# A change to a kernel

A Trainium2 kernel in raw Bass. Each change is traced through the code before it is run; then its result is given, and at the end why.

## The inputs

From the reference program:

~~~python
D_MODEL = 1024
BATCH = 1
SEQ = 256
DEPTH = 1
DEC_BATCH = 1
DEC_SEQ = 64
PAST_LEN = 256
CHUNK = 64
QBLOCK = 128
RMS_EPS = 1e-6
SSM_GROUPS = 32
SSM_GROUP_CH = 16
SSM_WIDTH = SSM_GROUPS * SSM_GROUP_CH
SSM_STATE = 64
DT_MIN = 0.001
DT_MAX = 0.1
MLA_HEADS = 8
QK_NOPE = 64
QK_ROPE = 32
QK_HEAD = QK_NOPE + QK_ROPE
V_HEAD = 64
Q_LORA = 384
KV_LORA = 256
ROPE_BASE = 10000.0
MLA_WIDTH = MLA_HEADS * V_HEAD
MEM_TOKENS = 256
MEM_HEADS = 4
MEM_HEAD = 128
MEM_WIDTH = MEM_HEADS * MEM_HEAD
N_BRANCHES = 3
IN_WIDTH = SSM_WIDTH + Q_LORA + KV_LORA + QK_ROPE + MEM_WIDTH + N_BRANCHES * D_MODEL
N_EXPERT_GROUPS = 4
EXPERTS_PER_GROUP = 8
N_EXPERTS = N_EXPERT_GROUPS * EXPERTS_PER_GROUP
TOP_K_IN_GROUP = 2
EXPERT_FF = 256
kernel_name = "hybrid_s5_mla_memxattn_hiermoe_stream_step"
~~~

The reference program's inputs, by name, type and shape:

~~~text
x_prompt: float32 [1, 256, 1024]
x_sample: float32 [1, 64, 1024]
cache_mla_ckv: float32 [1, 1, 256, 256]
cache_mla_kpe: float32 [1, 1, 256, 32]
cache_ssm_re: float32 [1, 1, 32, 64]
cache_ssm_im: float32 [1, 1, 32, 64]
cache_mem_k: float32 [1, 1, 256, 4, 128]
cache_mem_v: float32 [1, 1, 256, 4, 128]
mem_prompt: float32 [1, 256, 1024]
g_attn: float32 [1, 1024]
w_in: float32 [1, 1024, 4768]
ssm_a_re: float32 [1, 32, 64]
ssm_a_im: float32 [1, 32, 64]
ssm_log_dt: float32 [1, 32]
ssm_b_re: float32 [1, 32, 64, 16]
ssm_b_im: float32 [1, 32, 64, 16]
ssm_c_re: float32 [1, 32, 16, 64]
ssm_c_im: float32 [1, 32, 16, 64]
ssm_d: float32 [1, 512]
w_glu: float32 [1, 512, 2048]
g_qlat: float32 [1, 384]
w_uq: float32 [1, 384, 768]
g_kvlat: float32 [1, 256]
w_ukv: float32 [1, 256, 1024]
g_qn: float32 [1, 96]
g_kn: float32 [1, 96]
w_o_mla: float32 [1, 512, 1024]
g_mem: float32 [1, 1024]
w_mem_kv: float32 [1, 1024, 1024]
g_mqn: float32 [1, 128]
g_mkn: float32 [1, 128]
w_o_mem: float32 [1, 512, 1024]
w_out: float32 [1, 1024, 1024]
g_ffn: float32 [1, 1024]
w_rg: float32 [1, 1024, 4]
b_rg: float32 [1, 4]
w_re: float32 [1, 1024, 32]
b_re: float32 [1, 4, 8]
w_e1: float32 [1, 32, 1024, 256]
w_e3: float32 [1, 32, 1024, 256]
w_e2: float32 [1, 32, 256, 1024]
~~~

## The kernel

This version passes the check below. Parts that the changes do not touch are left out, as marked.

~~~python
import math
from contextlib import ExitStack
import numpy as np
import concourse.bass as bass
from concourse import mybir
F32 = mybir.dt.float32
I32 = mybir.dt.int32
ALU = mybir.AluOpType
ACT = mybir.ActivationFunctionType
AX = mybir.AxisListType
D = 1024
KD = D // 128
SEQ, DEC, PAST, MEMT = 256, 64, 256, 256
TOK = SEQ + DEC
TILES = [(0, 128), (128, 128), (256, 64)]
NT = len(TILES)
# ... lines 17 to 26 left out
NG, EPG = 4, 8
NE, FF = NG * EPG, 256
B = 32
PAIRS, TEAM = NE // 2, 128 // B
TEAMS = NE // TEAM
NJ = (TOK - 1) // B
NOV = (2 * TOK - NE) // B
NBLK = NE + NOV
# ... lines 35 to 43 left out
def layout(parts):
    at, out = 0, {}
    for name, n in parts:
        out[name] = (at, at + n)
# ... lines 48 to 54 stand in the diff
    def put(name, value):
        a, b = CONST[name] if name in CONST else [NCONST + x for x in EARLY[name]]
        c[:, a:b] = np.asarray(value, np.float32).reshape(128, b - a)
    p = np.arange(128)
    put("ident", np.eye(128))
    put("upper", p[:, None] < p[None, :])
    put("ones", np.ones((128, 128)))
    inv = (10000.0 ** (-np.arange(ROPE // 2, dtype=np.float32) / (ROPE // 2))).astype(np.float32)
    rope = np.zeros((128, 3, 2, ROPE), np.float32)
    for n in range(3):
        ang = (p + 128 * n).astype(np.float32)[:, None] * inv[None, :]
        rope[:, n, 0] = np.concatenate([np.cos(ang), np.cos(ang)], 1)
        rope[:, n, 1] = np.concatenate([-np.sin(ang), np.sin(ang)], 1)
    put("rope", rope)
    chunk = p[:, None] // 64
    put("mask0", np.where(p[None, :] // 64 <= chunk, 0, NEG))
    put("mask1", np.where(np.arange(256)[None, :] // 64 <= 2 + chunk, 0, NEG))
    put("iota", np.tile(np.arange(128), (128, 1)))
    put("sel_b", np.stack([p // ST == 0, p // ST == 1], 1))
    even = (p // CH) % 2 == 0
# ... lines 75 to 81 stand in the diff
SLOT_OF = [n % 3 for n in range(len(CHUNKS))]
def groups_of(name):
    return OGROUPS if name.startswith("out") else DGROUPS
def over_d(name, kt, per_tile, slots):
    CHUNKS.extend((f"{name}{g}", kt, per_tile * nd) for g, (d0, nd) in enumerate(groups_of(name)))
# ... lines 87 to 96 left out
CHUNK_NO = {c[0]: n for n, c in enumerate(CHUNKS)}
# ... lines 98 to 102 left out
KQ_UNITS = [("k", j, half) for j in range(5) for half in (0, 1)] + [("q", t, half) for t in range(NT) for half in (0, 1)]
# ... lines 104 to 123 left out
def middle():
# ... lines 125 to 128 left out
    def put(*step):
        nonlocal spent, turn
        out.append(step)
        spent += WORK.get(step[0], 0.5)
        if later:
            out.append(later.pop(0))
        if started and turn < GP and spent >= turn * PACE and not any(x[0].startswith("turn") for x in later):
            start_turn()
# ... lines 137 to 146 left out
        for _ in range(n):
# ... lines 148 to 214 left out
    for t in whole:
        put("mla", "OT", t)
# ... lines 217 to 223 left out
    put("last_y")
    gelu_of(3)
    fill(1)
    put("finals")
    fill(KD)
    for d in range(KD):
        put("outB", d)
    out.extend(later)
# ... lines 232 to 238 stand in the diff
NOT_UNITS = ("turn_in", "turn_scan", "turn_back", "norm_qm", "norm_mk", "norm_kq", "norm_ql", "norm_ck",
             "z0", "z1", "z2", "z3", "last_y", "finals", "s5_sin")
def emptier(unit):
    if unit[0] in ("mem", "mla"):
        return {"S": "act", "PT": "act", "O": "dve", "OT": "act"}[unit[1]]
    return "dve" if unit[0].startswith("out") else "act"
def units_in_order():
    out = [(("xT", t, g), "act") for t in range(NT) for g in range(2)]
    out += [(("u", m), "act") for m in range(4)] + [("par", "act")]
# ... lines 248 to 278 left out
NORM_HEADS = {"x": 1, "m": 1, "ql": 1, "ck": 1, "qm": MH, "mk": MH, "kq": 4, "f": 1}
def norm_rows(key):
# ... lines 281 to 283 left out
    if kind == "kq":
        what, j, _ = KQ_UNITS[n]
        return KEYS[j][1] if what == "k" else TILES[j][1]
    return TILES[n][1]
class Steps:
    def __init__(self, eng, own):
        self.eng, self.own, self.count = eng, own, {}
    def mark(self, ins, sem=None, by=1):
        sem = self.own if sem is None else sem
        ins.then_inc(sem, by)
        self.count[sem] = self.count.get(sem, 0) + by
        return sem, self.count[sem]
    def after(self, *marks):
        for sem, n in marks:
            self.eng.wait_ge(sem, n)
def build(nc, a, o, scratch):
    ctx = ExitStack()
    with ctx:
        def sem(name):
            return ctx.enter_context(nc.semaphore(name))
        def size(shape, dt=F32):
            return -(-mybir.dt.size(dt) * int(np.prod(shape[1:])) // 32) * 32
        def place(at, *tensors):
            out = []
            for name, shape, *dt in tensors:
                out.append(nc.alloc_sbuf_tensor_at(name, shape, dt[0] if dt else F32, offset=at))
                at += size(shape, *dt)
            return out, at
        at0 = 16512
        (X0,), at1 = place(at0, ("X0", [128, NT, D]))
        (qT,), _ = place(at0, ("qT", [128, H, TOK]))
# ... lines 315 to 323 stand in the diff
        (gateB,), _ = place(at4, ("gateB", [128, KD, TOK]))
        (h2,), _ = place(at4, ("h2", [128, NT, D]))
        (qlat, ckv), at6 = place(at5, ("qlat", [128, NT, QL]), ("ckv", [128, 5, KVL + ROPE]))
        (gateA,), _ = place(at5, ("gateA", [128, KD, TOK]))
        (h2T,), _ = place(at5, ("h2T", [128, KD, TOK]))
# ... lines 329 to 348 stand in the diff
        (mkT, qmT), _ = place(at8 + 22528, ("mkT", [128, 2, MH, MEMT]), ("qmT", [128, MH, TOK]))
        (ckT, qlT, V, kT), _ = place(at8, ("ckT", [128, 2, 576]), ("qlT", [128, 3, TOK]), ("V", [128, 5, 512]), ("kT", [128, H, 576]))
        (braw, bpad, craw, cpad), _ = place(at9, ("braw", [128, 2, GP, CH]), ("bpad", [128, 2, GP, 2, CH]), ("craw", [128, 2, 4, ST]),
                                            ("cpad", [128, 2, 4, 2, ST]))
        (P, PT, O), at10 = place(at9, ("P", [128, 2, 512]), ("PT", [128, 2, 512]), ("O", [128, NT, 512]))
        (early,), at11 = place(at10, ("early", [128, NEARLY]))
        (cosT, sinT, wB, wC, rotA, rotB, rotC, hS), at12 = place(
            at11, ("cosT", [128, GP, WIN]), ("sinT", [128, GP, WIN]), ("wB", [128, 2, 4, 128]), ("wC", [128, 2, 4, 128]),
            ("rotA", [128, 2, TOK]), ("rotB", [128, 2, TOK]), ("rotC", [128, 2, TOK]), ("hS", [128, 2, 2, TOK]))
        (finrow,), _ = place(at11, ("finrow", [GP, 4, 128]))
        (hT, oTmem, oTmla), at13 = place(at12, ("hT", [128, KD, TOK]), ("oTmem", [128, 4, TOK]), ("oTmla", [128, 4, TOK]))
        (gsmall,), _ = place(at12 + size(hT.shape) + size(oTmem.shape), ("gsmall", [128, QL + KVL + 2 * QK + 2 * MD]))
        late = max(at13, at8 + 4 * 16384 + 5 * 8192)
        (uT, gelu, mtmp, mergedT, *W), at14 = place(late, ("uT", [128, 4, TOK]), ("gelu", [128, 2, TOK]), ("mtmp", [128, 2, TOK]),
                                                    ("mergedT", [128, KD, TOK]), *[(f"W{i}", [128, WSLOT]) for i in range(WSLOTS)])
        gsig = gelu
        (s5raw, dtraw), _ = place(late + 10240, ("s5raw", [GP, 5, 128]), ("dtraw", [GP, 2]))
        E13, E2 = [None] * UPS, [None] * DOWNS
        at = at8
        for kind, n in (("up", 0), ("up", 1), ("down", 0), ("down", 1), ("up", 2), ("up", 3), ("down", 2), ("down", 3), ("down", 4)):
            if kind == "up":
                (E13[n],), at = place(at, (f"E13_{n}", [128, 2, KD, FF]))
            else:
                (E2[n],), at = place(at, (f"E2_{n}", [128, 2, D]))
        (E2[5], E13[4], E13[5], E13[6]), at15 = place(late, ("E2_5", [128, 2, D]), *[(f"E13_{n}", [128, 2, KD, FF]) for n in (4, 5, 6)])
        PS = ctx.enter_context(nc.psum_tensor("PS", [128, 8, 512], F32))
        BU, YB = 5, 7
        def const(name, rows_=128):
            x, y = CONST[name] if name in CONST else EARLY[name]
            return (cst if name in CONST else early)[0:rows_, x:y]
        ident = const("ident")
        rope = const("rope").rearrange("p (n c d) -> p n c d", n=3, c=2)
# ... lines 381 to 383 left out
        g_qn, g_kn = gsmall[:, o1:o1 + QK], gsmall[:, o1 + QK:o1 + 2 * QK]
        g_mq, g_mk = gsmall[:, o1 + 2 * QK:o1 + 2 * QK + MD], gsmall[:, o1 + 2 * QK + MD:]
        names = """x0_loaded x1_loaded x2_loaded x_again gattn_loaded params_loaded const_loaded early_loaded gains_loaded mem_loaded s5_loaded cache_loaded
            gffn_loaded router_loaded psum_full emptied_act emptied_dve sums_ready rstd_ready h_ready mem_ready
# ... lines 388 to 396 stand in the diff
        up_loaded = [sem(f"up_loaded{i}") for i in range(UPS)]
        down_loaded = [sem(f"down_loaded{i}") for i in range(DOWNS)]
        def bank(key):
            return PS[:, UNIT_NO[key] % RING, :]
        def emptied_at(n):
            who = UNITS[n][1]
            return s["emptied_" + who], sum(1 for _, w in UNITS[:n + 1] if w == who)
        def chunk(name, kt, cols):
            return W[SLOT_OF[CHUNK_NO[name]]][:, 0:kt * cols].rearrange("p (k n) -> p k n", k=kt)
        def chunk_view(name):
            _, kt, cols = CHUNKS[CHUNK_NO[name]]
            return chunk(name, kt, cols)
        def chunk_source(name):
# ... lines 410 to 412 left out
            cols = CHUNKS[CHUNK_NO[name]][2]
            first = {"u0": C_U, "u1": C_U + 256, "ql": C_QL, "kv": C_KV, "qm0": C_QM, "qm1": C_QM + 256}
            if name in first:
                return [(dst, w_in[:, :, first[name]:first[name] + cols])]
# ... lines 417 to 446 left out
        def _(sp):
# ... lines 448 to 509 left out
            sp.wait_ge(s["psum_full"], UNIT_NO["mla", "S", len(MLA_UNITS) - 1] + 1)
# ... lines 511 to 552 left out
            for p in range(PAIRS):
                sp.wait_ge(s["ab_full"], p + 1)
# ... lines 555 to 561 left out
            sp.wait_ge(s["ov_ready"], 2)
            blocks = sp.value_load(ovi[0:1, NOV:NOV + 1], min_val=0, max_val=NOV)
            with sp.Fori(0, NOV) as i:
                with sp.If(i < blocks):
                    e = sp.value_load(ovi[0:1, bass.ds(i, 1)], min_val=0, max_val=NE - 1)
                    sp.wait_ge(s["ov_done"], i + 1)
                    for n in range(2):
                        sp.dma_start(E13[0][:, n, :, :], e13_src[n][:, bass.ds(e, 1), :, :].rearrange("p e k n -> p (e k) n"))\
                            .then_inc(s["ov_w"], 16)
                    sp.dma_start(E2[0][:], e2_src[:, bass.ds(e, 1), :, :].rearrange("p e k n -> p (e k) n")).then_inc(s["ov_w"], 16)
            sp.wait_ge(s["ov_done"], blocks + 1)
            for n, (t, cs) in enumerate(SUMS):
                f, rows_ = TILES[t]
                sp.wait_ge(s["sum_added"], ADDS * (TEAMS - 1) + min(n + len(cs), ADDS))
# ... lines 576 to 580 left out
        def _(pe):
            mm = nc.tensor.matmul
# ... lines 583 to 676 left out
            def attention(kind, units, step, m):
# ... lines 678 to 688 left out
                    _, t, h0, nh = units[m]
# ... lines 690 to 795 left out
            def route(t):
# ... lines 797 to 806 left out
                token_major(("route", t), wr, 0, NG + NE, h2T, f, n, KD)
            for t, (f, n) in enumerate(TILES):
                for g, (d0, nd) in enumerate(DGROUPS):
# ... lines 810 to 813 left out
            pe.wait_ge(s["onehot_ready"], 1)
            out = begin("rank")
            both = Ek[:, 2]
            mm(out[:, 0:NE * NT], const("upper"), both.rearrange("p t e -> p (t e)"), start=True, stop=False)
            mm(out[:, NE * NT:NE * NT + NE], const("ones", DEC), both[0:DEC, NT - 1, :], start=False, stop=False)
            for t in range(NT - 1):
                ins = mm(out[:, NE * (t + 1):NE * (NT + 1)], const("ones"), both[:, t:t + 1, :].broadcast_to([128, NT - t, NE]),
                         start=False, stop=(t == NT - 2))
# ... lines 822 to 845 stand in the diff
                pe.wait_ge(s["xt_ready"], 2 * (p // 2) + 1)
                if p >= 2:
                    pe.wait_ge(s["hid_ready"], p - 1)
                for k in range(KD):
                    if k == 4:
                        pe.wait_ge(s["xt_ready"], 2 * (p // 2) + 2)
                    ins = up_products(k, [(2 * p + n) % UPS for n in range(2)], 64 * (p % 2), p % 2)
                ins.then_inc(s["ab_full"], 1)
            def up_products(k, slots, place_, par):
                for n, slot in enumerate(slots):
                    for j in range(2):
                        r = 64 * n + B * j
                        ins = mm(PS[r:r + B, 2 + par, 0:FF], xT[:, k, place_ + B * n:place_ + B * n + B],
                                 E13[slot][:, :, k, 128 * j:128 * j + 128], start=(k == 0), stop=(k == KD - 1))
                return ins
# ... lines 861 to 871 stand in the diff
                pe.wait_ge(s["ht_ready"], p + 1)
                if p > 0:
                    pe.wait_ge(s["y_dve"], p)
                    pe.wait_ge(s["y_act"], p)
                down_products([(2 * p + n) % DOWNS for n in range(2)], p % 2).then_inc(s["y_mm"], 1)
            def down_products(slots, par):
                for j in range(2):
                    for c in range(2):
                        for n, slot in enumerate(slots):
                            r = 64 * c + B * n
                            ins = mm(PS[r:r + B, 5, :], hidT[:, par, 64 * n + B * j:64 * n + B * j + B],
                                     E2[slot][:, j, 512 * c:512 * c + 512], start=(j == 0), stop=(j == 1))
                return ins
            def sum_products(n, places):
                t, cs = SUMS[n % len(SUMS)]
# ... lines 887 to 893 stand in the diff
                    m = len(SUMS) * g + n
                    if n == 0:
# ... lines 896 to 918 stand in the diff
            pe.wait_ge(s["ov_ready"], 2)
# ... lines 920 to 928 stand in the diff
                        ins = up_products(k, [0], 0, 0)
                    ins.then_inc(s["ov_ab"], 1)
                    pe.wait_ge(s["ov_hid"], i + 1)
# ... lines 932 to 938 stand in the diff
                            pe.wait_ge(s["ov_added"], ADDS * i + added_by(n - 2))
                        sum_products(n, B).then_inc(s["ov_sum_full"], 1)
        @block.scalar
        def _(act):
            st = Steps(act, s["act_step"])
            fn = nc.scalar.activation
            junk_at = [None] * 4
            def full(key):
                act.wait_ge(s["psum_full"], UNIT_NO[key] + 1)
                return bank(key)
            def empty(dst, src, func=ACT.Copy, **kw):
                return st.mark(fn(dst, src, func, **kw), s["emptied_act"])
            def sumsq(key, srcs, *after):
                n = norm_rows(key)
                st.after(*after)
                for h, src in enumerate(srcs):
# ... lines 955 to 1001 left out
            def s5_functions():
                act.wait_ge(s["s5_scaled"], 1)
                fn(s5tmp[:, 2, :], s5tmp[:, 0, :], ACT.Exp).then_inc(s["s5_mag_ready"], 1)
                act.wait_ge(s["s5_reduced"], 1)
                fn(s5tmp[:, 5, :], s5tmp[:, 4, :], ACT.Sin).then_inc(s["s5_sin_ready"], 1)
                fn(s5tmp[:, 6, :], s5tmp[:, 4, :], ACT.Sin, scale=0.5).then_inc(s["s5_sin_ready"], 1)
# ... lines 1008 to 1014 left out
            def attention(kind, units, step, m):
# ... lines 1016 to 1020 left out
                _, t, h0, nh = units[m]
# ... lines 1022 to 1073 left out
            def y_squared(t):
# ... lines 1075 to 1077 left out
                fn(gelu[:, t % 2, :], uT[:, t, :], ACT.Square).then_inc(s["y_square"], 1)
            def y_tanh(t):
                act.wait_ge(s["y_inner"], t + 1)
                fn(gelu[:, t % 2, :], gelu[:, t % 2, :], ACT.Tanh, scale=math.sqrt(2 / math.pi)).then_inc(s["y_tanh"], 1)
            run = {"mkT": memory_keys, "qmT": memory_queries, "qlT": query_latents, "ckT": key_latents, "kq": latents_up,
                   "kqT": heads_transposed, "s5_sin": s5_functions, "s5T": s5_operand, "finals": last_states, "z0": y_squared, "z2": y_tanh}
            for kind, *which in MIDDLE:
# ... lines 1085 to 1088 left out
                elif kind.startswith("gate"):
                    if (kind, which[0]) == ("gateA", 0):
                        act.wait_ge(s["stored"], 16 * 10)
                    dst = {"A": gateA, "B": gateB, "C": mergedT}[kind[-1]]
                    empty(dst[:, which[0], :], full((kind, which[0]))[:, 0:TOK], ACT.Tanh, scale=0.5)
                elif kind in CHUNK_NO:
                    projection(kind, *which)
            for d in range(KD):
                src = full(("glug", d))
                if d >= 2:
                    act.wait_ge(*emptied_at(UNIT_NO["gluv", d - 2]))
                empty(gsig[:, d % 2, :], src[:, 0:TOK], ACT.Tanh, scale=0.5)
            for t, (f, n) in enumerate(TILES):
                act.wait_ge(*emptied_at(UNIT_NO["wout", 2, t]))
                sumsq(("f", t), [X[0:n, t, :]])
                for g in range(2):
                    empty(h2T[:, 4 * g:4 * g + 4, f:f + n], full(("h2T", t, g))[:, 0:4 * n].rearrange("p (k n) -> p k n", k=4))
            act.wait_ge(s["logits_in"], 1)
# ... lines 1107 to 1118 stand in the diff
                if p >= 2:
                    act.wait_ge(s["ht_full"], p - 1)
                fn(hid[:, par, :], PS[:, 2 + par, 0:128], ACT.Tanh, scale=0.5).then_inc(s["tanh_ready"], 1)
            def y_copy(p):
                act.wait_ge(s["y_mm"], p + 1)
# ... lines 1124 to 1146 stand in the diff
        def _(dve):
            st = Steps(dve, s["dve_step"])
            V_ = nc.vector
            def full(key):
                dve.wait_ge(s["psum_full"], UNIT_NO[key] + 1)
                return bank(key)
            def link(ins, sem_=None):
                st.after(st.mark(ins, sem_))
# ... lines 1155 to 1157 left out
            def scaled_rows(dst, src, r, gain, ready):
                V_.scalar_tensor_tensor(dst, src, r, gain, ALU.mult, ALU.mult).then_inc(ready, 1)
            def scaled_heads(rows_, key, heads, gain, ready):
                n = norm_rows(key)
                r = norm(key)
                for h in range(heads):
                    ins = V_.scalar_tensor_tensor(rows_[:, h, :], rows_[:, h, :], r[:, h:h + 1], gain[0:n], ALU.mult, ALU.mult)
# ... lines 1165 to 1251 left out
            def attention(kind, units, step, m):
# ... lines 1253 to 1255 left out
                _, t, h0, nh = units[m]
# ... lines 1257 to 1290 left out
            def gated(kind, d):
# ... lines 1292 to 1367 left out
            V_.tensor_tensor(ex4[:, 0], lg[:, :, 0:NG], r8[:, 0, :, 0:1].broadcast_to([128, NT, NG]), ALU.subtract)\
                .then_inc(s["logits_in"], 1)
            st.after((s["dve_step"], st.count[s["dve_step"]]))
            link(V_.tensor_copy(rs[:, 0, :], i8[:, 0, :, 0]))
            link(V_.tensor_tensor(ex4[:, 2], const("iota")[:, None, 0:NG].broadcast_to([128, NT, NG]),
                                  rs[:, 0, :, None].broadcast_to([128, NT, NG]), ALU.is_equal))
# ... lines 1374 to 1381 left out
            V_.tensor_tensor(rs[:, 4, :], r8[:, 2, :, 1], r8[:, 2, :, 0], ALU.subtract).then_inc(s["logits_in"], 1)
# ... lines 1383 to 1387 left out
            def spread(x, m):
                return x[:, :, None].broadcast_to([128, NT, m])
# ... lines 1390 to 1394 left out
            V_.tensor_tensor(Ek[:, 2], Ek[:, 0], Ek[:, 1], ALU.add).then_inc(s["onehot_ready"], 1)
            dve.wait_ge(s["logits_exp"], 2)
            link(V_.tensor_reduce(rs[:, 8, :], ex4[:, 1], AX.X, ALU.add))
            link(V_.reciprocal(rs[:, 9, :], rs[:, 8, :]))
            link(V_.tensor_scalar(rs[:, 10, :], rs[:, 5, :], 1.0, None, ALU.add))
            link(V_.reciprocal(rs[:, 11, :], rs[:, 10, :]))
            rid, gates = rs[:, 20:22, :], rs[:, 22:24, :]
            link(V_.scalar_tensor_tensor(rs[:, 22, :], rs[:, 11, :], 0.5, rs[:, 9, :], ALU.mult, ALU.mult))
            link(V_.tensor_tensor(rs[:, 23, :], rs[:, 22, :], rs[:, 5, :], ALU.mult))
            src = full("rank")
            n_, nb, incl, excl = cnt[:, 0], cnt[:, 1], cnt[:, 2], cnt[:, 3]
            ek2 = rs[:, 1:3, :]
            rank2, j2, ex2, pos2, home = (rs[:, x:x + 2, :] for x in (12, 14, 16, 18, 6))
            ranks = src[:, 0:NT * NE].rearrange("p (t e) -> p t e", t=NT)
            def of_expert(dst, rows_):
                for k in range(2):
                    st.mark(V_.tensor_tensor(tp[:, k], Ek[:, k], rows_, ALU.mult))
                st.after((s["dve_step"], st.count[s["dve_step"]]))
                return V_.tensor_reduce(dst, tp[:, 0:2], AX.X, ALU.add)
            def wide(x, m):
                return x[:, :, :, None].broadcast_to([128, 2, NT, m])
            st.mark(V_.tensor_copy(n_, src[:, NT * NE:NT * NE + NE]))
            link(of_expert(rank2, ranks), s["emptied_dve"])
# ... lines 1418 to 1431 stand in the diff
                                     const("blocks")[:, None, :].broadcast_to([128, NE, NJ]), ALU.is_gt))
            link(V_.tensor_tensor(jcmp[:], wide(rank2, NJ), const("blocks")[:, None, None, :].broadcast_to([128, 2, NT, NJ]), ALU.is_ge))
            st.mark(V_.tensor_reduce(nb, ncmp[:], AX.X, ALU.add))
            link(V_.tensor_reduce(j2, jcmp[:], AX.X, ALU.add))
            link(V_.tensor_tensor_scan(incl, const("ones")[:, 0:NE], nb, 0.0, ALU.mult, ALU.add))
            link(V_.tensor_tensor(excl, incl, nb, ALU.subtract))
            link(of_expert(ex2, excl[:, None, :].broadcast_to([128, NT, NE])))
            link(V_.scalar_tensor_tensor(ex2, ex2, float(NE - 1), j2, ALU.add, ALU.add))
# ... lines 1440 to 1444 left out
            link(V_.scalar_tensor_tensor(rid, ex2, float(B), rank2, ALU.mult, ALU.add))
            link(V_.tensor_tensor(ovcmp[:], incl[0:1, None, :].broadcast_to([1, NOV, NE]),
                                  const("iota")[0:1, 0:NOV, None].broadcast_to([1, NOV, NE]), ALU.is_le))
            link(V_.tensor_reduce(ovf[:, 0, :], ovcmp[:], AX.X, ALU.add))
            link(V_.tensor_scalar(ovf[:, 1, :], ovf[:, 0, :], float(NE - 1), None, ALU.min))
# ... lines 1450 to 1462 stand in the diff
            def hidden_products(rows_, par, half, n, ready):
                h, ab = hid[0:rows_, par, :], PS[0:rows_, 2 + par, :]
                V_.scalar_tensor_tensor(h, h, 1.0, ab[:, 0:128], ALU.add, ALU.mult).then_inc(half, 1)
                dve.wait_ge(half, n + 1)
                V_.tensor_tensor(h, h, ab[:, 128:256], ALU.mult).then_inc(ready, 1)
            def hid_copy(p):
                par = p % 2
# ... lines 1470 to 1509 stand in the diff
                    dve.wait_ge(s["sum_full"], m + 1)
# ... lines 1511 to 1518 stand in the diff
                hid_copy(p)
                if p > 0 and p % 2 == 0:
                    add_team(p // 2 - 1, range(3, len(SUMS)))
                y_copy(p)
            add_team(TEAMS - 1, range(len(SUMS)))
            dve.wait_ge(s["sum_added"], ADDS * TEAMS)
            dve.sem_inc(s["ov_done"], 1)
            blocks = dve.value_load(ovi[0:1, NOV:NOV + 1], min_val=0, max_val=NOV)
# ... lines 1527 to 1543 stand in the diff
                    V_.tensor_copy(hidT[:, 0, :], PS[:, 4, 0:128]).then_inc(s["ov_ht_ready"], 1)
                    dve.wait_ge(s["ov_y_mm"], i + 1)
                    V_.tensor_copy(yb[0:B, 0, :], PS[0:B, 5, :]).then_inc(s["ov_step"], 1)
                    V_.tensor_copy(yb[0:B, 1, :], PS[64:64 + B, 5, :]).then_inc(s["ov_y_dve"], 1)
                    dve.wait_ge(s["ov_step"], OV_STEPS * i + OV_STEPS)
                    dve.wait_ge(s["ov_y_dve"], i + 1)
                    for n in range(len(SUMS)):
                        dve.wait_ge(s["ov_sum_full"], len(SUMS) * i + n + 1)
                        for ins in sums_of(n):
                            ins.then_inc(s["ov_added"], 1)
                    dve.wait_ge(s["ov_added"], ADDS * i + ADDS)
                    dve.sem_inc(s["ov_done"], 1)
        @block.gpsimd
        def _(pool):
            st = Steps(pool, s["pool_step"])
            g_ = nc.gpsimd
            def link(ins, sem_=None):
                st.after(st.mark(ins, sem_))
            def norms(first, last):
                for n in range(first, last):
                    key = NORMS[n]
                    rows_, heads = norm_rows(key), NORM_HEADS[key[0]]
# ... lines 1566 to 1573 left out
            tmp = [s5tmp[:, n, :] for n in range(19)]
            pool.wait_ge(*emptied_at(UNIT_NO["par"]))
# ... lines 1576 to 1611 left out
            pool.wait_ge(s["psum_full"], UNIT_NO["xT", NT - 1, 1] + 1)
# ... lines 1613 to 1662 left out
    scratch = {"h2": nc.dram_tensor("h2_rows", (TOK, D), F32, kind="Internal").ap(),
               "y": nc.dram_tensor("expert_rows", (NBLK * B, D), F32, kind="Internal").ap()}
# ... lines 1665 to 1667 left out
~~~

## The check

Each version is built for the chip and then run in the instruction-level simulator with its race detector on. The run must end, and the outputs must be finite and agree with the reference within bounds. A version can fail by a data race, a semaphore race, a deadlock, NaN or inf, wrong values, a read of memory that it has not written, or a refusal by the build. The simulator fills memory that was never written with NaN and refuses most reads of bytes that still belong to an earlier tile. The race detector takes semaphore waits and drains, with what follows from them, as order. Queue order serves between TensorE's matmuls and transposes, except in the row-tile case below; on another engine it does not order a compute instruction's write after an earlier compute instruction's read, whatever the distance. It also counts as data races, when nothing orders them, two engines on one PSUM bank and 32-partition quadrant, reads included; two matmuls from different row tiles of one tiling mode into one bank and quadrant; and two Pool instructions in which different Q7 cores both read or both write the same 16 partitions, the cores being counted from each operand's start partition. A wait on an engine's compute instruction covers its earlier compute instructions. Most reads of SBUF or PSUM bytes last written under another tensor's name are refused, padding included.

## Change 1, to the kernel above

~~~diff
--- before.py
+++ after.py
@@ -48,7 +48,7 @@
         at += n
     return out, at
 CONST, NCONST = layout([("ident", 128), ("upper", 128), ("ones", 128), ("iota", 128), ("blocks", NJ),
-                        ("teams", TEAMS), ("places", TEAMS + 1)])
+                        ("teams", TEAMS)])
 EARLY, NEARLY = layout([("rope", 3 * 2 * ROPE), ("mask0", 128), ("mask1", 256), ("sel_b", 2), ("sel_c", 4)])
 def constants():
     c = np.zeros((128, NCONST + NEARLY), np.float32)
@@ -75,7 +75,6 @@
     put("sel_c", np.stack([even, ~even, -1.0 * even, -1.0 * ~even], 1))
     put("blocks", np.tile(B * np.arange(1, NJ + 1), (128, 1)))
     put("teams", np.tile(128 * np.arange(TEAMS), (128, 1)))
-    put("places", p[:, None] + 128 * np.arange(TEAMS + 1)[None, :])
     return c
 CHUNKS = [("u0", KD, 256), ("u1", KD, 256), ("qm0", KD, 256), ("qm1", KD, 256), ("mk0", KD, 256),
           ("mk1", KD, 256), ("mv0", KD, 256), ("mv1", KD, 256), ("ql", KD, QL), ("kv", KD, KVL + ROPE)]
@@ -232,7 +231,7 @@
     return out
 SUMS = [(0, (0,)), (0, (1,)), (1, (0,)), (1, (1,)), (2, (0, 1))]
 ADDS = sum(len(cs) for _, cs in SUMS)
-OV_STEPS = 7
+OV_STEPS = 11
 def added_by(n):
     return ADDS * (n // len(SUMS)) + sum(len(cs) for _, cs in SUMS[:n % len(SUMS) + 1])
 MIDDLE = middle()
@@ -315,9 +314,11 @@
         (X,), _ = place(at0, ("X", [128, NT, D]))
         (cst, halves), at2 = place(at1, ("cst", [128, NCONST]), ("halves", [128, 4]))
         (sums, rstd, means), at3 = place(at2, ("sums", [128, len(NORMS), 4]), ("rstd", [128, len(NORMS), 4]), ("means", [128, len(NORMS), 4]))
-        (hid, hidT, WG, tmp), _ = place(at2, ("hid", [128, 2, 128]), ("hidT", [128, 2, 128]), ("WG", [128, TOK]), ("tmp", [128, NT, 128]))
-        (diag, rid_ov, place_ov), _ = place(at2 + 512, ("diag", [128, 4, TOK]), ("rid_ov", [128, 2, NT]), ("place_ov", [128, 1]))
+        (hid, hidT, WG, tmp, rid_ov), _ = place(at2, ("hid", [128, 2, 128]), ("hidT", [128, 2, 128]), ("WG", [128, TOK]), ("tmp", [128, NT, 128]),
+                                          ("rid_ov", [128, 2, NT]))
+        (ovcmp,), ov_end = place(at2 + size(hid.shape) + size(hidT.shape) + size(WG.shape), ("ovcmp", [1, NOV, NE]))
         (grow,), at4 = place(at3, ("grow", [128, D]))
+        assert ov_end <= at4
         (Hn,), at5 = place(at4, ("Hn", [128, NT, D]))
         (bbar, btmp), _ = place(at4, ("bbar", [128, 2, GP, CH]), ("btmp", [128, 4, GP, CH]))
         (KQ, ropet), _ = place(at4, ("KQ", [128, KQ_BUFS, 4, QK]), ("ropet", [128, 2, 2, 4, ROPE]))
@@ -329,20 +330,19 @@
         (Ek, ncmp, jcmp, cnt, tp), _ = place(
             at5, ("Ek", [128, 3, NT, NE]), ("ncmp", [128, NE, NJ]), ("jcmp", [128, 2, NT, NJ]), ("cnt", [128, 4, NE]),
             ("tp", [128, 2, NT, NE]))
-        (yb, ridgate, S, xT), _ = place(at5, ("yb", [128, 2, D // 2]), ("ridgate", [128, 4, TOK]), ("S", [128, NT, 128]),
-                                        ("xT", [128, KD, 128]))
-        (ovcmp,), _ = place(at5 + size(yb.shape), ("ovcmp", [1, NOV, NE]))
+        (yb, xg, S, Sg, xT), at_routes = place(at5, ("yb", [128, 2, D // 2]), ("xg", [128, D]), ("S", [128, NT, 128]), ("Sg", [128, NT, 128]),
+                                               ("xT", [128, KD, 128]))
         (wr, brow, lg, r8, i8, ex4, prod), at7 = place(
             at6, ("wr", [128, KD, NG + NE]), ("brow", [128, NG + NE]), ("lg", [128, NT, 40]), ("r8", [128, 4, NT, 8]),
             ("i8", [128, 2, NT, 8], mybir.dt.uint32), ("ex4", [128, 3, NT, NG]), ("prod", [128, NT, EPG, NG]))
         (s5par, s5tmp, dskip, carry, finals, soft), _ = place(
             at6, ("s5par", [128, 5, GP]), ("s5tmp", [128, 19, GP]), ("dskip", [128, 4]), ("carry", [128, 2, 3, 4]),
             ("finals", [128, 2, 2, GP]), ("soft", [128, 4, 3, 4]))
-        at8 = at5 + size(yb.shape) + size(ridgate.shape) + size(S.shape) + size(xT.shape) + 768
+        at8 = at_routes + 768
         (junk,), junk_end = place(at7, ("junk", [128, D], mybir.dt.bfloat16))
-        (rs, ridg, ovf, ovi), routes_end = place(at8 - 768, ("rs", [128, 24, NT]), ("ridg", [128, 2, NT, TEAMS]), ("ovf", [1, 2, NOV]),
+        (rs, ridg, ovf, ovi), routes_end = place(at_routes, ("rs", [128, 24, NT]), ("ridg", [128, 2, NT, TEAMS]), ("ovf", [1, 2, NOV]),
                                                  ("ovi", [1, NOV + 1], I32))
-        assert at7 <= at8 - 768 and routes_end <= at8 and junk_end <= at8
+        assert at7 <= at_routes and routes_end <= at8 and junk_end <= at8
         memory = [("mk", [128, 2, 2, 512]), ("mv", [128, 2, 2, 512]), ("qmem", [128, NT, MH * MD])]
         (mk, mv, qmem, mem, memT), at9 = place(at8, *memory, ("mem", [128, 2, D]), ("memT", [128, KD, MEMT]))
         at9 = at8 + 38912
@@ -388,9 +388,9 @@
             s5_raw_ready s5_scaled s5_mag_ready s5_reduced s5_sin_ready s5_den s5_rden s5_tables s5_padded
             bu_full bu_free h_state y_full y_skipped y_square y_inner y_tanh z_ready finals_copied finals_full
             finals_out ql_ready ck_ready qm_ready mk_ready scores_max kq_ready merged h2_ready
-            logits_in logits_exp onehot_ready ov_ready chosen diag_ready spread_full spread_ready weights_ready xt_full xt_ready
+            logits_in logits_exp onehot_ready ov_ready chosen gated rows_full rows_ready weights_full weights_ready xt_full xt_ready
             ab_full tanh_ready hid_ready ht_full ht_ready y_mm y_dve y_act sum_full sum_added
-            ov_w ov_chosen ov_weights ov_xt_full ov_xt_ready ov_ab ov_tanh ov_hid ov_ht_full ov_ht_ready ov_y_mm ov_y_dve ov_sum_full
+            ov_w ov_chosen ov_gated ov_rows_full ov_rows_ready ov_weights_full ov_weights_ready ov_xt_full ov_xt_ready ov_ab ov_tanh ov_hid ov_ht_full ov_ht_ready ov_y_mm ov_y_dve ov_sum_full
             ov_added ov_step ov_done stored pe_passed act_step dve_step pool_step dve_moe ov_half""".split()
         s = {n: sem(n) for n in names}
         chunk_loaded = [sem(f"chunk_loaded{i}") for i in range(WSLOTS)]
@@ -822,24 +822,33 @@
             end(ins)
             pe.wait_ge(s["emptied_dve"], sum(1 for _, w in UNITS if w == "dve"))
             pe.wait_ge(s["emptied_act"], sum(1 for _, w in UNITS if w == "act"))
-            def chosen_rows(ks, cols, full):
-                for k in ks:
+            def chosen_rows(full):
+                for c in range(2):
                     for t, (f, n) in enumerate(TILES):
-                        ins = mm(PS[:, k // 4, 128 * (k % 4):128 * (k % 4) + cols], h2[0:n, t, k::KD], S[0:n, t, 0:cols],
-                                 start=(t == 0), stop=(t == NT - 1))
+                        ins = mm(PS[:, c, :], S[0:n, t, :], h2[0:n, t, 512 * c:512 * c + 512], start=(t == 0), stop=(t == NT - 1))
+                    ins.then_inc(full, 1)
+            def choose(g):
+                pe.wait_ge(s["chosen"], g + 1)
+                if g > 0:
+                    pe.wait_ge(s["xt_ready"], 2 * g)
+                chosen_rows(s["rows_full"])
+            def row_transposes(full):
+                for k in range(KD):
+                    ins = nc.tensor.transpose(PS[:, k // 4, 128 * (k % 4):128 * (k % 4) + 128], xg[:, k::KD], ident)
                     if k % 4 == 3:
                         ins.then_inc(full, 1)
-            def choose(g, ks):
-                if ks[0] == 0:
-                    pe.wait_ge(s["chosen"], g + 1)
-                    if g > 0:
-                        pe.wait_ge(s["xt_ready"], 2 * g)
-                chosen_rows(ks, 128, s["xt_full"])
-            def spread_tables():
-                pe.wait_ge(s["diag_ready"], 1)
-                for n in range(4):
-                    ins = mm(PS[:, 4 + n, 0:TOK], const("ones"), diag[:, n, :], start=True, stop=True)
-                ins.then_inc(s["spread_full"], 1)
+            def x_transposes(g):
+                pe.wait_ge(s["rows_ready"], 2 * g + 2)
+                row_transposes(s["xt_full"])
+            def weight_transposes(full):
+                for t, (f, n) in enumerate(TILES):
+                    ins = nc.tensor.transpose(PS[:, 7, f:f + n], Sg[0:n, t, :], ident[0:n, 0:n])
+                ins.then_inc(full, 1)
+            def spread(g):
+                pe.wait_ge(s["gated"], g + 1)
+                if g > 0:
+                    pe.wait_ge(s["sum_added"], added_by(len(SUMS) * (g - 1) + 3))
+                weight_transposes(s["weights_full"])
             def up(p):
                 for e in (2 * p, 2 * p + 1):
                     pe.wait_ge(up_loaded[e % UPS], 32 * (e // UPS + 1))
@@ -861,11 +870,9 @@
             def hid_transpose(p):
                 par = p % 2
                 pe.wait_ge(s["hid_ready"], p + 1)
-                if p >= 2:
-                    pe.wait_ge(s["ht_ready"], p - 1)
-                if p == 0:
-                    pe.wait_ge(s["spread_ready"], 1)
-                nc.tensor.transpose(PS[:, 4, 128 * par:128 * par + 128], hid[:, par, :], ident).then_inc(s["ht_full"], 1)
+                if p > 0:
+                    pe.wait_ge(s["ht_ready"], p)
+                nc.tensor.transpose(PS[:, 4, 0:128], hid[:, par, :], ident).then_inc(s["ht_full"], 1)
             def down(p):
                 for e in (2 * p, 2 * p + 1):
                     pe.wait_ge(down_loaded[e % DOWNS], 16 * (e // DOWNS + 1))
@@ -887,7 +894,7 @@
                 f, rows_ = TILES[t]
                 for c in cs:
                     r = 64 * c if len(cs) > 1 else 0
-                    ins = mm(PS[r:r + rows_, 6 + n % 2, :], WG[0:places, f:f + rows_], yb[0:places, c, :], start=True, stop=True)
+                    ins = mm(PS[r:r + rows_, 6 + n % len(SUMS) % 2, :], WG[0:places, f:f + rows_], yb[0:places, c, :], start=True, stop=True)
                 return ins
             def add_team(g, ns):
                 for n in ns:
@@ -896,23 +903,26 @@
                         pe.wait_ge(s["weights_ready"], g + 1)
                         pe.wait_ge(s["y_dve"], 2 * g + 2)
                         pe.wait_ge(s["y_act"], 2 * g + 2)
-                    if m >= 2:
+                        if g > 0:
+                            pe.wait_ge(s["sum_added"], ADDS * g)
+                    if n >= 2:
                         pe.wait_ge(s["sum_added"], added_by(m - 2))
                     sum_products(m, 128).then_inc(s["sum_full"], 1)
-            choose(0, range(KD))
+            choose(0)
+            x_transposes(0)
             for p in range(PAIRS):
                 up(p)
-                if p == 0:
-                    spread_tables()
-                elif p % 2 == 0:
+                if p > 0 and p % 2 == 0:
                     add_team(p // 2 - 1, range(3))
-                elif p < PAIRS - 1:
-                    choose(p // 2 + 1, range(6))
+                elif p % 2 == 1 and p < PAIRS - 1:
+                    choose(p // 2 + 1)
                 hid_transpose(p)
                 if p > 0 and p % 2 == 0:
                     add_team(p // 2 - 1, range(3, len(SUMS)))
                 elif p % 2 == 1 and p < PAIRS - 1:
-                    choose(p // 2 + 1, range(6, KD))
+                    x_transposes(p // 2 + 1)
+                if p % 2 == 0:
+                    spread(p // 2)
                 down(p)
             add_team(TEAMS - 1, range(len(SUMS)))
             pe.wait_ge(s["sum_added"], ADDS * TEAMS)
@@ -920,9 +930,13 @@
             blocks = pe.value_load(ovi[0:1, NOV:NOV + 1], min_val=0, max_val=NOV)
             with pe.Fori(0, NOV) as i:
                 with pe.If(i < blocks):
-                    pe.wait_ge(s["ov_chosen"], i + 1)
+                    pe.wait_ge(s["ov_chosen"], NT * i + NT)
                     pe.sem_inc(s["pe_passed"], 1)
-                    chosen_rows(range(KD), B, s["ov_xt_full"])
+                    chosen_rows(s["ov_rows_full"])
+                    pe.wait_ge(s["ov_rows_ready"], 2 * i + 2)
+                    row_transposes(s["ov_xt_full"])
+                    pe.wait_ge(s["ov_gated"], i + 1)
+                    weight_transposes(s["ov_weights_full"])
                     pe.wait_ge(s["ov_xt_ready"], 2 * i + 2)
                     pe.wait_ge(s["ov_w"], 48 * i + 48)
                     for k in range(KD):
@@ -932,7 +946,7 @@
                     nc.tensor.transpose(PS[:, 4, 0:128], hid[:, 0, :], ident).then_inc(s["ov_ht_full"], 1)
                     pe.wait_ge(s["ov_ht_ready"], i + 1)
                     down_products([0], 0).then_inc(s["ov_y_mm"], 1)
-                    pe.wait_ge(s["ov_weights"], i + 1)
+                    pe.wait_ge(s["ov_weights_ready"], i + 1)
                     pe.wait_ge(s["ov_y_dve"], i + 1)
                     for n in range(len(SUMS)):
                         if n >= 2:
@@ -1107,12 +1121,22 @@
             fn(ex4[:, 1], ex4[:, 0], ACT.Exp).then_inc(s["logits_exp"], 1)
             act.wait_ge(s["logits_in"], 2)
             fn(rs[:, 5, :], rs[:, 4, :], ACT.Exp).then_inc(s["logits_exp"], 1)
+            def copies(g, full, dst, ready, *after):
+                for h in range(2):
+                    act.wait_ge(full, 2 * g + h + 1)
+                    for x in after if h == 0 else ():
+                        act.wait_ge(*x)
+                    fn(dst[:, 512 * h:512 * h + 512], PS[:, h, :], ACT.Copy).then_inc(ready, 1)
+            xT_flat = xT[:].rearrange("p k n -> p (k n)")
+            def row_copies(g):
+                copies(g, s["rows_full"], xg, s["rows_ready"], *([(s["xt_full"], 2 * g)] if g > 0 else []))
             def x_copies(g):
-                for h in range(2):
-                    act.wait_ge(s["xt_full"], 2 * g + h + 1)
-                    if g > 0:
-                        act.wait_ge(s["ab_full"], 2 * g)
-                    fn(xT[:, 4 * h:4 * h + 4, :].rearrange("p k n -> p (k n)"), PS[:, h, :], ACT.Copy).then_inc(s["xt_ready"], 1)
+                copies(g, s["xt_full"], xT_flat, s["xt_ready"], *([(s["ab_full"], 2 * g)] if g > 0 else []))
+            def weight_copy(g):
+                act.wait_ge(s["weights_full"], g + 1)
+                if g > 0:
+                    act.wait_ge(s["sum_full"], len(SUMS) * g)
+                fn(WG[:], PS[:, 7, 0:TOK], ACT.Copy).then_inc(s["weights_ready"], 1)
             def gate(p):
                 par = p % 2
                 act.wait_ge(s["ab_full"], p + 1)
@@ -1124,23 +1148,28 @@
                 if p >= 2 and p % 2 == 0:
                     act.wait_ge(s["sum_full"], len(SUMS) * (p // 2))
                 fn(yb[64 * (p % 2):64 * (p % 2) + 64, 1, :], PS[64:128, 5, :], ACT.Copy).then_inc(s["y_act"], 1)
+            row_copies(0)
             x_copies(0)
             for p in range(PAIRS):
                 gate(p)
-                if p == 0:
-                    act.wait_ge(s["spread_full"], 1)
-                    fn(ridgate[:], PS[:, 4:8, 0:TOK], ACT.Copy).then_inc(s["spread_ready"], 1)
-                if p % 2 == 1 and p < PAIRS - 1:
+                if p % 2 == 0:
+                    weight_copy(p // 2)
+                elif p < PAIRS - 1:
+                    row_copies(p // 2 + 1)
                     x_copies(p // 2 + 1)
                 y_copy(p)
             act.wait_ge(s["ov_ready"], 2)
             blocks = act.value_load(ovi[0:1, NOV:NOV + 1], min_val=0, max_val=NOV)
             with act.Fori(0, NOV) as i:
                 with act.If(i < blocks):
+                    act.wait_ge(s["ov_rows_full"], 2 * i + 2)
+                    for h in range(2):
+                        fn(xg[:, 512 * h:512 * h + 512], PS[:, h, :], ACT.Copy).then_inc(s["ov_rows_ready"], 1)
                     act.wait_ge(s["ov_xt_full"], 2 * i + 2)
                     for h in range(2):
-                        fn(xT[:, 4 * h:4 * h + 4, 0:B], PS[:, h, :].rearrange("p (k n) -> p k n", k=4)[:, :, 0:B], ACT.Copy)\
-                            .then_inc(s["ov_xt_ready"], 1)
+                        fn(xT_flat[:, 512 * h:512 * h + 512], PS[:, h, :], ACT.Copy).then_inc(s["ov_xt_ready"], 1)
+                    act.wait_ge(s["ov_weights_full"], i + 1)
+                    fn(WG[:], PS[:, 7, 0:TOK], ACT.Copy).then_inc(s["ov_weights_ready"], 1)
                     act.wait_ge(s["ov_ab"], i + 1)
                     fn(hid[0:64, 0, :], PS[0:64, 2, 0:128], ACT.Tanh, scale=0.5).then_inc(s["ov_tanh"], 1)
         @block.vector
@@ -1418,14 +1447,32 @@
             st.mark(V_.tensor_scalar(pos2, rank2, float(B), FAR, ALU.is_ge, ALU.mult))
             link(V_.scalar_tensor_tensor(home, ek2, float(B), rank2, ALU.mult, ALU.add))
             link(V_.tensor_tensor(home, home, pos2, ALU.add))
-            def same(dst, x, cols):
-                return V_.tensor_tensor(dst, const("iota")[:, None, 0:cols].broadcast_to([128, NT, cols]),
-                                        x[:, :, None].broadcast_to([128, NT, cols]), ALU.is_equal)
-            def chosen(x):
-                st.mark(same(S[:], x[0], 128))
-                link(same(tmp[:], x[1], 128))
-                V_.tensor_tensor(S[:], S[:], tmp[:], ALU.add).then_inc(s["chosen"], 1)
-            chosen([home[:, k, :] for k in range(2)])
+            def first_places(t, x, cols):
+                return V_.tensor_scalar(S[:, t, 0:cols], const("iota")[:, 0:cols], x[:, 0, t], None, ALU.is_equal)
+            def all_places(t, x, cols):
+                return V_.scalar_tensor_tensor(S[:, t, 0:cols], const("iota")[:, 0:cols], x[:, 1, t], S[:, t, 0:cols], ALU.is_equal, ALU.add)
+            def gated_places(k, t, x, cols):
+                return V_.tensor_scalar((Sg, tmp)[k][:, t, 0:cols], const("iota")[:, 0:cols], x[:, k, t], gates[:, k, t:t + 1],
+                                        ALU.is_equal, ALU.mult)
+            def all_gated(cols):
+                return V_.tensor_tensor(Sg[:, :, 0:cols], Sg[:, :, 0:cols], tmp[:, :, 0:cols], ALU.add)
+            def choose(x):
+                for t in range(NT):
+                    at_ = st.mark(first_places(t, x, 128))
+                st.after(at_)
+                for t in range(NT):
+                    ins = all_places(t, x, 128)
+                    if t < NT - 1:
+                        st.mark(ins)
+                ins.then_inc(s["chosen"], 1)
+            def weigh(x):
+                for k in range(2):
+                    for t in range(NT):
+                        at_ = st.mark(gated_places(k, t, x, 128))
+                st.after(at_)
+                all_gated(128).then_inc(s["gated"], 1)
+            choose(home[:, :, :, None])
+            weigh(home[:, :, :, None])
             st.mark(V_.tensor_tensor(ridg[:], wide(home, TEAMS), const("teams")[:, None, None, :].broadcast_to([128, 2, NT, TEAMS]),
                                      ALU.subtract))
             st.mark(V_.tensor_tensor(ncmp[:], n_[:, :, None].broadcast_to([128, NE, NJ]),
@@ -1450,13 +1497,6 @@
             V_.tensor_copy(ovi[:, 0:NOV], ovf[:, 1, :]).then_inc(s["ov_ready"], 1)
             V_.tensor_copy(ovi[:, NOV:], incl[0:1, NE - 1:NE]).then_inc(s["ov_ready"], 1)
             st.mark(V_.tensor_scalar(rid_ov[:], rid, float(NE * B), None, ALU.subtract))
-            st.mark(V_.tensor_copy(place_ov[:], const("places")[:, TEAMS:]))
-            for t, (f, n) in enumerate(TILES):
-                last = V_.tensor_tensor(diag[:, :, f:f + n], ident[:, None, 0:n].broadcast_to([128, 4, n]),
-                                        rs[:, 20:24, t, None].broadcast_to([128, 4, n]), ALU.mult)
-                if t < NT - 1:
-                    st.mark(last)
-            last.then_inc(s["diag_ready"], 1)
             def hidden(p):
                 dve.wait_ge(s["tanh_ready"], p + 1)
                 hidden_products(128, p % 2, s["dve_moe"], p, s["hid_ready"])
@@ -1470,40 +1510,26 @@
                 dve.wait_ge(s["ht_full"], p + 1)
                 if p >= 2:
                     dve.wait_ge(s["y_mm"], p - 1)
-                V_.tensor_copy(hidT[:, par, :], PS[:, 4, 128 * par:128 * par + 128]).then_inc(s["ht_ready"], 1)
+                V_.tensor_copy(hidT[:, par, :], PS[:, 4, 0:128]).then_inc(s["ht_ready"], 1)
             def y_copy(p):
                 dve.wait_ge(s["y_mm"], p + 1)
                 if p >= 2 and p % 2 == 0:
                     dve.wait_ge(s["sum_full"], len(SUMS) * (p // 2))
                 V_.tensor_copy(yb[64 * (p % 2):64 * (p % 2) + 64, 0, :], PS[0:64, 5, :]).then_inc(s["y_dve"], 1)
-            halves_ = (WG[:], tmp[:].rearrange("p t n -> p (t n)")[:, 0:TOK])
-            def weight(k, rows_, place_):
-                return V_.scalar_tensor_tensor(halves_[k][0:rows_], ridgate[0:rows_, k, :], place_[0:rows_], ridgate[0:rows_, 2 + k, :],
-                                               ALU.is_equal, ALU.mult)
-            def both_weights(rows_):
-                return V_.tensor_tensor(WG[0:rows_, :], WG[0:rows_, :], halves_[1][0:rows_], ALU.add)
-            def next_team(p):
-                g = p // 2
-                if p < PAIRS - 1:
-                    dve.wait_ge(s["xt_full"], 2 * g + 2)
-                    if g > 0:
-                        dve.wait_ge(s["weights_ready"], g)
-                    chosen([ridg[:, k, :, g + 1] for k in range(2)])
-                dve.wait_ge(s["spread_ready"], 1)
-                if g > 0:
-                    dve.wait_ge(s["sum_full"], len(SUMS) * g)
-                dve.wait_ge(s["chosen"], min(g + 2, TEAMS))
-                for k in range(2):
-                    at_ = st.mark(weight(k, 128, const("places")[:, g:g + 1]))
-                st.after(at_)
-                both_weights(128).then_inc(s["weights_ready"], 1)
+            def next_team(g):
+                dve.wait_ge(s["rows_full"], 2 * g)
+                dve.wait_ge(s["weights_full"], g)
+                dve.wait_ge(s["gated"], g)
+                x = ridg[:, :, :, g:g + 1]
+                choose(x)
+                weigh(x)
             def sums_of(n):
                 t, cs = SUMS[n % len(SUMS)]
                 rows_ = TILES[t][1]
                 for c in cs:
                     r = 64 * c if len(cs) > 1 else 0
                     x = X[0:rows_, t, 512 * c:512 * c + 512]
-                    yield V_.tensor_tensor(x, x, PS[r:r + rows_, 6 + n % 2, :], ALU.add)
+                    yield V_.tensor_tensor(x, x, PS[r:r + rows_, 6 + n % len(SUMS) % 2, :], ALU.add)
             def add_team(g, ns):
                 for n in ns:
                     m = len(SUMS) * g + n
@@ -1511,8 +1537,8 @@
                     for ins in sums_of(m):
                         ins.then_inc(s["sum_added"], 1)
             for p in range(PAIRS):
-                if p % 2 == 1:
-                    next_team(p)
+                if p % 2 == 1 and p < PAIRS - 1:
+                    next_team(p // 2 + 1)
                 hidden(p)
                 if p > 0 and p % 2 == 0:
                     add_team(p // 2 - 1, range(3))
@@ -1527,17 +1553,18 @@
             with dve.Fori(0, NOV) as i:
                 with dve.If(i < blocks):
                     dve.wait_ge(s["ov_done"], i + 1)
-                    same(S[:, :, 0:B], rid_ov[:, 0], B).then_inc(s["ov_step"], 1)
-                    same(tmp[:, :, 0:B], rid_ov[:, 1], B).then_inc(s["ov_step"], 1)
-                    dve.wait_ge(s["ov_step"], OV_STEPS * i + 2)
-                    V_.tensor_tensor(S[:, :, 0:B], S[:, :, 0:B], tmp[:, :, 0:B], ALU.add).then_inc(s["ov_chosen"], 1)
+                    x = rid_ov[:, :, :, None]
+                    for t in range(NT):
+                        first_places(t, x, B).then_inc(s["ov_step"], 1)
+                    dve.wait_ge(s["ov_step"], OV_STEPS * i + 3)
+                    for t in range(NT):
+                        all_places(t, x, B).then_inc(s["ov_chosen"], 1)
+                    for k in range(2):
+                        for t in range(NT):
+                            gated_places(k, t, x, B).then_inc(s["ov_step"], 1)
+                    dve.wait_ge(s["ov_step"], OV_STEPS * i + 9)
+                    all_gated(B).then_inc(s["ov_gated"], 1)
                     V_.tensor_scalar(rid_ov[:], rid_ov[:], float(B), None, ALU.subtract).then_inc(s["ov_step"], 1)
-                    dve.wait_ge(s["ov_chosen"], i + 1)
-                    for k in range(2):
-                        weight(k, B, place_ov).then_inc(s["ov_step"], 1)
-                    dve.wait_ge(s["ov_step"], OV_STEPS * i + 5)
-                    both_weights(B).then_inc(s["ov_weights"], 1)
-                    V_.tensor_scalar(place_ov[:], place_ov[:], float(B), None, ALU.add).then_inc(s["ov_step"], 1)
                     dve.wait_ge(s["ov_tanh"], i + 1)
                     hidden_products(64, 0, s["ov_half"], i, s["ov_hid"])
                     dve.wait_ge(s["ov_ht_full"], i + 1)
~~~

### Trace

1. The hunks in order.
- Constants: `places` is dropped from `CONST` and `constants()`. `OV_STEPS` goes from 7 to 11.
- At `at2`: `diag` and `place_ov` go, `rid_ov` follows `tmp`, and `ovcmp` moves onto `tmp`'s offset.
- At `at5`: `ridgate` is replaced by `xg` and `Sg`. `at8` is now `at_routes + 768`.
- Semaphores: new `gated`, `rows_full`, `rows_ready`, `weights_full` and their `ov_` twins.
- TensorE: `chosen_rows` writes banks 0 and 1, `row_transposes` banks 0 and 1, `weight_transposes` bank 7. `hid_transpose` always writes `PS[:, 4, 0:128]`. The sum bank becomes `6 + n % 5 % 2`. The main loop and the overflow loop are reordered.
- ScalarE: `row_copies`, `x_copies` and `weight_copy`, and the same copies in the overflow loop.
- VectorE: `choose` and `weigh` write `S`, `Sg` and `tmp`, first called right after `home` is formed. `next_team(g)` and the overflow body are rewritten.

2. Space. The old block at `at5` was 4096 + 5120 + 1536 + 4096 = 14848 bytes. The new one is 4096 + 4096 + 1536 + 1536 + 4096 = 15360, so `at8` rises by 512. `cst` loses TEAMS + 1 = 9 columns. The growth is small and the total cannot be formed from the printed lines.

3. Where do the new `S` and `Sg` sit against the routing tensors? Constants: NE = 32, TEAMS = 8, NJ = 319 // 32 = 9, NOV = 608 // 32 = 19.
- Routing block from `at5`: `Ek` 1152 bytes, `ncmp` 1152, `jcmp` 216 padded to 224, `cnt` 512, `tp` 768. It ends at 3808, inside `yb`, which is first written after `y_mm`.
- New offsets from `at5`: `xg` 4096 to 8192, `S` 8192 to 9728, `Sg` 9728 to 11264, `xT` 11264 to 15360.
- `h2T` fills `at5` to 10240. `at6` is `at5` + 4608 (`qlat`) + the size of `ckv`. With 288 columns, `ckv` is 5760 bytes and `at6` is 10368.
- So `Sg` covers the first 896 bytes of `wr` (1152 bytes). It also covers the tail of `h2T`. Both are read by the route matmuls.
- VectorE passes `full("rank")` before `weigh`. The rank matmuls follow the route matmuls on TensorE, so this wait covers those reads.

4. `xT` now starts at 11264; before it started at 10752. It lies over `lg`, `r8` and `ex4`. The ScalarE write follows `xt_full`, which follows `chosen`. VectorE's last read of `ex4` is `link(V_.tensor_reduce(rs[:, 8, :], ex4[:, 1], ...))`, which precedes `chosen`. That closes this overlap.

5. `ovcmp` is `[1, 19, 32]`, 2432 bytes on partition 0. Its offset is `at2 + size(hid.shape) + size(hidT.shape) + size(WG.shape)` = `at2` + 1024 + 1024 + 1280 = `at2` + 3328. `tmp` is placed at the same offset and runs to 4864. `rid_ov` is 24 bytes padded to 32, at 4864. `ovcmp` runs to 5760 and so overlaps both.

6. `ovcmp` against `rid_ov`: `link(V_.tensor_reduce(ovf[:, 0, :], ovcmp[:], ...))` waits for the read of `ovcmp` to complete. `rid_ov[:]` is written afterwards under its own name. This pair is ordered.

7. `ovcmp` against `tmp`: is the write of `ovcmp` ordered after the read of `tmp` in the first `weigh`?
- The read is `all_gated(128).then_inc(s["gated"], 1)`, and VectorE does not wait on `gated` there.
- Between it and the `ovcmp` write stand several `link(...)` calls, for example `link(V_.tensor_tensor(jcmp[:], ...))`. Each waits on a later VectorE instruction.
- By the check's rule a wait on an engine's compute instruction covers its earlier compute instructions, so the read of `tmp` is covered.
- The next read of `tmp` is in `next_team(1)`, where `gated_places(1, t, ...)` first rewrites all of it under its own name.

8. Inside `choose` and `weigh`. `first_places` runs three times, then `st.after(at_)`, then `all_places` reads `S`. In `weigh`, six writes are followed by `st.after(at_)` and then the add. `next_team(g)` holds three waits:
- `rows_full >= 2g`: TensorE has read `S` for team g-1.
- `weights_full >= g`: TensorE has read `Sg`.
- `gated >= g`: VectorE's own reads are done.

The scalars `x[:, k, t]` are `[128, 1]` fp32 operands, which are legal pointer scalars.

9. Banks 0 and 1.
- `choose(g)` waits `xt_ready >= 2g`, so the copies out of team g-1's transposes are done.
- `x_transposes(g)` waits `rows_ready >= 2g + 2`, so both row copies are done before the banks are overwritten.
- `row_copies(g)` waits `xt_full >= 2g` before rewriting `xg`. `x_copies(g)` waits `ab_full >= 2g`, which for g = 1 is `up(0)` and `up(1)`.

10. Bank 7. Sums n = 1 and n = 3 of each team use it, and n = 0, 2, 4 use bank 6.
- `spread(g)` waits `added_by(5(g-1) + 3)`. For g = 1 that is 4, the add of n = 3. For g = 7 it is `added_by(33)` = 40.
- Sum n = 1 of team g follows the `weights_ready >= g + 1` wait at n = 0, so ScalarE has left the bank.
- n = 0 waits `sum_added >= 6g`, which covers both adds of the previous n = 4 in bank 6.
- `weight_copy(g)` waits `sum_full >= 5g` before rewriting `WG`.

11. Bank 4. `hid_transpose(p)` waits `ht_ready >= p`, the copy of p-1. The removed `spread_ready` wait guarded only the removed spread tables.

12. Is there a cycle?
- p = 0: `spread(0)` needs `gated` 1, given early. ScalarE runs `gate(0)`, `weight_copy(0)`, `y_copy(0)`.
- p = 1: VectorE's `next_team(1)` needs `rows_full` 2, `weights_full` 1 and `gated` 1, all given earlier. TensorE runs `up(1)`, `choose(1)`, `hid_transpose(1)`, `x_transposes(1)`, `down(1)`. ScalarE's `gate(1)` comes before `row_copies(1)`, so `hidden(1)` is free to run.
- p = 2: `spread(1)` needs `sum_added` 4. VectorE adds n = 3 after `hid_copy(2)`, needing only `sum_full` 4.
- p = 15: no new team. `chosen` and `gated` both end at 8.

No cycle appears on these trips.

13. Overflow counts. `ov_step` increments per trip: 3 + 6 + 1 + 1 (the `yb` copy) = 11, matching `OV_STEPS`. The waits at 11i + 3 and 11i + 9 match the positions. `ov_chosen` gives 3 per trip and is waited at 3i + 3.

14. The `rid_ov -= B` write follows the `ov_step >= 11i + 9` wait, which covers the `gated_places` reads and the earlier `all_places` reads. `all_gated` does not read `rid_ov`.

15. In the overflow loop only columns 0:B of `S` and `Sg` are renewed. The other columns hold finite values from team 7. `up_products(k, [0], 0, 0)` reads `xT[:, k, 0:B]`, and `sum_products(n, B)` reads `WG[0:B]`, so the stale places go unused.

16. Overflow ordering across trips. VectorE's trip begins after `ov_added`, which follows the TensorE sums. Those follow `ov_weights_ready` and `ov_xt_ready`. The ScalarE writes of `xg`, `xT` and `WG` follow TensorE marks that come later than the previous reads.

17. Values. `S[token, place]` as the stationary operand gives the gathered rows. Transposing `xg[:, k::KD]` gives the same layout as the old `h2[0:n, t, k::KD]`. In the main loop the weights use `home` minus the team offset, not `rid`. Overflowed tokens are pushed FAR in `home`; in `rid` they land beyond NE·B, judging by `rid_ov`. Lines 1440 to 1444 are left out. Rows 64 to 127 of tile 2 of `S`, `Sg` and `h2` are not read by TensorE (`0:n`).

18. Weighing. No certain fault was found. The riskiest new access is the `ovcmp` write over `tmp` after `all_gated`. It is closed by the intervening `link(V_.tensor_tensor(jcmp[:], ...))`. The remaining risk is the 512-byte growth against an unseen total. The forecast is a pass.

Verdict before the run: it passes the check (chance of passing: 72 in 100).

### Result

The version passed the check.

## Why change 1 passed

A near version failed with a data race:

~~~text
PsumBankConflict: PSUM bank conflict (core 0): DVE READ(PS) and the earlier PE WRITE(PS) both use PSUM bank 4, partitions 0-31, and nothing orders them: the earlier instruction is PE instruction #1168 and engine DVE is only synchronized with PE instructions through #1165.
Prior Instruction I-2121 :  PE Matmult out=[dt.float32@PS_set+2432:[[4096, 128], [1, 64]]] in=[dt.float32@cst_52_set:[[529, 64], [1, 64]], dt.float32@Sg_83_set+256:[[384, 64], [1, 128]]] start_tensor_calc=True stop_tensor_calc=True is_transpose=True tile_size=(64, 128) tile_position=(0, 0)  update:S[weights_full]++1
[cut]
~~~

From that version to this one (the hunks that bear on the fault; one other is left out):

~~~diff
--- before.py
+++ after.py
@@ -843,10 +843,10 @@
             def weight_transposes(full):
                 for t, (f, n) in enumerate(TILES):
-                    ins = nc.tensor.transpose(PS[:, 4, 128 + f:128 + f + n], Sg[0:n, t, :], ident[0:n, 0:n])
+                    ins = nc.tensor.transpose(PS[:, 7, f:f + n], Sg[0:n, t, :], ident[0:n, 0:n])
                 ins.then_inc(full, 1)
             def spread(g):
                 pe.wait_ge(s["gated"], g + 1)
                 if g > 0:
-                    pe.wait_ge(s["weights_ready"], g)
+                    pe.wait_ge(s["sum_added"], added_by(len(SUMS) * (g - 1) + 3))
                 weight_transposes(s["weights_full"])
             def up(p):
@@ -895,5 +895,5 @@
                 for c in cs:
                     r = 64 * c if len(cs) > 1 else 0
-                    ins = mm(PS[r:r + rows_, 6 + n % 2, :], WG[0:places, f:f + rows_], yb[0:places, c, :], start=True, stop=True)
+                    ins = mm(PS[r:r + rows_, 6 + n % len(SUMS) % 2, :], WG[0:places, f:f + rows_], yb[0:places, c, :], start=True, stop=True)
                 return ins
             def add_team(g, ns):
@@ -904,5 +904,7 @@
                         pe.wait_ge(s["y_dve"], 2 * g + 2)
                         pe.wait_ge(s["y_act"], 2 * g + 2)
-                    if m >= 2:
+                        if g > 0:
+                            pe.wait_ge(s["sum_added"], ADDS * g)
+                    if n >= 2:
                         pe.wait_ge(s["sum_added"], added_by(m - 2))
                     sum_products(m, 128).then_inc(s["sum_full"], 1)
@@ -1135,5 +1137,5 @@
                 if g > 0:
                     act.wait_ge(s["sum_full"], len(SUMS) * g)
-                fn(WG[:], PS[:, 4, 128:128 + TOK], ACT.Copy).then_inc(s["weights_ready"], 1)
+                fn(WG[:], PS[:, 7, 0:TOK], ACT.Copy).then_inc(s["weights_ready"], 1)
             def gate(p):
                 par = p % 2
@@ -1528,5 +1530,5 @@
                     r = 64 * c if len(cs) > 1 else 0
                     x = X[0:rows_, t, 512 * c:512 * c + 512]
-                    yield V_.tensor_tensor(x, x, PS[r:r + rows_, 6 + n % 2, :], ALU.add)
+                    yield V_.tensor_tensor(x, x, PS[r:r + rows_, 6 + n % len(SUMS) % 2, :], ALU.add)
             def add_team(g, ns):
                 for n in ns:
~~~

The fragile place is the PSUM bank that `weight_transposes` writes. At p = 0, TensorE issues `hid_transpose(p)`, then `spread(p // 2)`, and waits for the copy of that transpose (`ht_ready` at p + 1) only in `down(p)`. VectorE's `hid_copy(p)` reads `PS[:, 4, 0:128]` after `ht_full` and, from p = 2 on, after `y_mm` of `down(p - 2)`; at even p, where `spread(p // 2)` is issued, neither wait covers it.

The near version wrote `PS[:, 4, 128 + f:128 + f + n]`. The message's offset 2432 = 4·512 + 128 + 256 is the third tile's transpose (I-2121, #1168). VectorE was synchronized through #1165, three instructions earlier, likely `hid_transpose(0)`; the read is likely `hid_copy(0)`. The columns are disjoint.

The rule comes from the message, and the Trainium skill's "PSUM — Partial Sum Buffer" agrees: two engines on one bank and quadrant collide even at different addresses, so they need an order.

This version writes `PS[:, 7, f:f + n]`, which leaves the transposes of `hid` as the only writes to bank 4 in the expert loops. Bank 7 is shared with the sums, and these are among the lines that order banks 6 and 7:
- `6 + n % len(SUMS) % 2` gives bank 7 to sums 1 and 3 of every team.
- `spread(g)` waits `added_by(len(SUMS) * (g - 1) + 3)`, which is 4 for g = 1.
- The team's sums wait `weights_ready`, raised by ScalarE's copy from bank 7.
- `ADDS * g` guards bank 6 across teams.

Dropping any one of these was not run, nor was the chip.

The trace in hindsight. Step 10 decided it: it traced the main loop's users of bank 7 and the waits between them. Step 11 covered bank 4. Step 18 ranked the `ovcmp` write as riskiest, while the near run points at the weight transposes' bank.

Step 2 is false in "`at8` rises by 512". The block at `at5` grows by 512, but `cst` shrinks from 2176 to 2144 padded bytes (538 to 529 columns), so `at8` rises by 480. Step 18 repeats the figure of 512 for the growth.

Step 3 (route matmuls before rank) and step 17 (`rid` of overflowed tokens) rested on left-out lines. The pass settles the space doubt and the values for these inputs. It does not show how many overflow trips ran, so steps 13 to 16 may be unexercised.

To carry over. When a change adds a TensorE output to PSUM, list every engine's access to that bank and quadrant, whatever the columns. For each read by another engine, find the wait that puts the new write before it or after it.
